# A change to a kernel

A Trainium2 kernel in raw Bass. Each change is traced through the code before it is run; then its result is given, and at the end why.

## The inputs

From the reference program:

~~~python
D_MODEL = 1024
BATCH = 1
SEQ = 1024
DEPTH = 1
GRID_W = 64
CTX_LEN = 256
D_SSD = D_MODEL
SSD_HEADDIM = 64
SSD_HEADS = D_SSD // SSD_HEADDIM
SSD_GROUPS = 4
SSD_HEADS_PER_GROUP = SSD_HEADS // SSD_GROUPS
SSD_STATE = 128
CONV_W = 5
CHUNK = 128
CONV_DIM = D_SSD + 2 * SSD_GROUPS * SSD_STATE
D_FOURIER = D_MODEL // 2
FOURIER_GROUPS = 4
FOURIER_CH = D_FOURIER // FOURIER_GROUPS
D_MIX = D_SSD + D_FOURIER
D_PROJ = D_SSD + CONV_DIM + 2 * SSD_HEADS + D_FOURIER
N_EXPERT_GROUPS = 4
EXPERTS_PER_GROUP = 8
N_EXPERTS = N_EXPERT_GROUPS * EXPERTS_PER_GROUP
TOP_K_INNER = 2
D_EXPERT = D_MODEL // 2
EXPERT_BLOCK = 128
EPS = 1e-6
SSM_WIDTH = D_MODEL // 2
SSM_GROUP_CH = 16
SSM_GROUPS = SSM_WIDTH // SSM_GROUP_CH
SSM_STATE = 64
SGU_WIDTH = D_MODEL // 2
SGU_HEADS = 8
SGU_HEAD_DIM = SGU_WIDTH // SGU_HEADS
SGU_CHUNK = 128
IN_WIDTH = SSM_WIDTH + 2 * SGU_WIDTH
N_GROUPS = 4
N_EXPERTS_2 = N_GROUPS * EXPERTS_PER_GROUP
TOP_K = 2
D_FF_EXPERT = D_MODEL // 2
def setup_inputs(seed=0):
    out = dict(first_inputs(seed))
    for name, value in second_inputs(seed + 1).items():
        if name != "x":
            out[name + "_2"] = value
    return out
def setup_inputs(seed=0):
    import zlib
    import numpy as np
    out = dict(_drawn_inputs(seed))
    spreads = {}
    factors = {}
    for name, (base, spread) in spreads.items():
        noise = np.random.default_rng([zlib.crc32(name.encode()), seed]).standard_normal(out[name].shape)
        drawn = base * np.exp(spread * noise) if base else spread * noise
        out[name] = jnp.asarray(drawn.astype(out[name].dtype))
    for name, factor in factors.items():
        out[name] = (out[name] * factor).astype(out[name].dtype)
    return out
~~~

## The kernel

This version passes the check below. Parts that the changes do not touch are left out, as marked.

~~~python
import math
from contextlib import ExitStack
import concourse.bass as bass
from concourse import mybir
P = 128
D = 1024
SEQ = 1024
T = SEQ // P
J = D // P
N_EXPERTS = 32
# ... lines 11 to 21 stand in the diff
I32 = mybir.dt.int32
U32 = mybir.dt.uint32
ALU = mybir.AluOpType
ACT = mybir.ActivationFunctionType
AX = mybir.AxisListType
def bc(ap, n, axis):
    wide = ap.unsqueeze(axis)
# ... lines 29 to 31 left out
def moe_phase(nc, tag, x_in, mod, norm_w, w_rg, b_rg, w_re, b_re, w_gate, w_up, w_down, yrows, pool_dma, keep):
    xr_dram = nc.dram_tensor(f"{tag}_xr", (SEQ, D), F32, kind="Internal").ap()
    blk_dram = nc.dram_tensor(f"{tag}_blk", (1, 4 * NPAIR), I32, kind="Internal").ap()
    x_t = x_in.rearrange("(t p) d -> t p d", p=P)
    xr_t = xr_dram.rearrange("(t p) d -> t p d", p=P)
    NE, NG = w_gate.shape[0], w_re.shape[0]
# ... lines 38 to 44 stand in the diff
            return ctx.enter_context(nc.sbuf_tensor(f"{tag}_{name}", shape, dt))
        def sem(name):
# ... lines 47 to 49 left out
        X, ident = kept("X", [P, T, D]), kept("ident", [P, P])
        gate1, gate2, ss, rstd = (kept(n, [P, T]) for n in ("gate1", "gate2", "ss", "rstd"))
        pos1, pos2 = kept("pos1", [P, T], I32), kept("pos2", [P, T], I32)
        NB = NPAIR + 2
# ... lines 54 to 66 stand in the diff
            return (gb_dram, ub_dram)[p // 2][e][p % 2] if p < 4 else db_dram[e][p - 4]
        with ExitStack() as c2:
            def sb2(name, shape, dt=F32):
                return c2.enter_context(nc.sbuf_tensor(f"{tag}_{name}", shape, dt))
# ... lines 71 to 86 left out
            iota_p = sb2("iota_p", [P, 1])
            tokf = sb2("tokf", [P, T])
            iota_s = sb2("iota_s", [P, NHI])
# ... lines 90 to 111 left out
            nbig, nsml = sb2("nbig", [P, NE]), sb2("nsml", [P, NE])
            thr = sb2("thr", [P, NE])
            onese = sb2("onese", [P, NE])
            bend, send = sb2("bend", [P, NE]), sb2("send", [P, NE])
            bst, sst = sb2("bst", [P, NE]), sb2("sst", [P, NE])
            sbase, bbase = sb2("sbase", [P, NE]), sb2("bbase", [P, NE])
            half, npair, over, gain = (sb2(n, [P, 1]) for n in ("half", "npair", "over", "gain"))
# ... lines 119 to 122 left out
            early = sb2("early", [P, NE])
# ... lines 124 to 130 stand in the diff
            ps_l = ps2("ps_l", [P, T, 64])
            ps_q = ps2("ps_q", [P, 2, 512])
            ps_r, ps_c = (ps_q[:, 0, h * T * NE:(h + 1) * T * NE].rearrange("p (t e) -> p t e", e=NE) for h in range(2))
            ps_f = ps_q[:, 1, 0:2 * NB].rearrange("p (c i) -> p c i", c=2)
            ps_e = ps_q[:, 0, 0:NB]
# ... lines 136 to 156 left out
            s_ft, s_fi, s_step, s_zero, s_spread, s_we = (sem(k) for k in ("ft", "fi", "step", "zero", "spread", "we"))
            s_st = sem("st")
            s_sr = [sem(f"sr{r}") for r in range(RXS)]
            with nc.Block() as block:
# ... lines 161 to 182 left out
                def _(pool):
# ... lines 184 to 193 left out
                    nc.gpsimd.affine_select(out=SU[:, :], in_=ones[:, :], compare_op=ALU.is_gt, fill=0.0, base=0,
                                            pattern=[[1, P]], channel_multiplier=-1).then_inc(s_const, 1)
                    nc.gpsimd.affine_select(out=ident[:, :], in_=ones[:, :], compare_op=ALU.is_equal, fill=0.0,
                                            base=0, pattern=[[1, P]], channel_multiplier=-1).then_inc(s_const, 1)
# ... lines 198 to 209 stand in the diff
                        pool.wait_ge(s_sr[r], 16 * (T // RXS))
                    pool.wait_ge(s_zero, 3)
                    pool.wait_ge(s_fi, 2)
                    nc.gpsimd.indirect_dma_start(x_a[:, :], None, xr_dram,
                                                 bass.IndirectOffsetOnAxis(ap=idx_a[:, 0:1], axis=0),
                                                 bounds_check=SEQ - 1, oob_is_err=False).then_inc(s_xb[0], 16)
                    nc.gpsimd.indirect_dma_start(x_b[:, :], None, xr_half,
                                                 bass.IndirectOffsetOnAxis(ap=idx_b[:, 0:1], axis=0),
                                                 bounds_check=2 * SEQ - 1, oob_is_err=False).then_inc(s_xb[1], 16)
# ... lines 219 to 302 left out
                def _(v):
                    n = [0]
                    def link(ins):
                        n[0] += 1
                        ins.then_inc(s_d, 1)
                        v.wait_ge(s_d, n[0])
# ... lines 309 to 350 left out
                    v.sem_inc(s_step, 1)
# ... lines 352 to 386 left out
                    n_big, n_sml = bend[:, NE - 1:NE], send[:, NE - 1:NE]
                    v.sem_inc(s_step, 1)
                    link(nc.vector.tensor_tensor(half[:, :], n_big, n_sml, ALU.add))
                    link(nc.vector.tensor_scalar(half[:, :], half[:, :], 0.5, 0.25, ALU.mult, ALU.add))
# ... lines 391 to 397 stand in the diff
                    link(nc.vector.tensor_scalar(sbase[:, :], sbase[:, :], gain[:, 0:1], over[:, 0:1], ALU.mult, ALU.add))
                    link(nc.vector.scalar_tensor_tensor(out=sbase[:, :], in0=sst[:, :], scalar=float(PAIR), in1=sbase[:, :],
                                                        op0=ALU.mult, op1=ALU.add))
                    link(nc.vector.tensor_tensor(sbase[:, :], sbase[:, :], thr[:, :], ALU.subtract))
                    link(nc.vector.tensor_scalar(bbase[:, :], bst[:, :], float(PAIR), None, ALU.mult))
                    v.sem_inc(s_step, 1)
# ... lines 404 to 414 left out
                    for Mk, pos in ((M1, pos1), (M2, pos2)):
# ... lines 416 to 422 left out
                        link(nc.vector.scalar_tensor_tensor(out=pl[:, :], in0=ph[:, :], scalar=-float(SB), in1=posf[:, :],
                                                            op0=ALU.mult, op1=ALU.add))
                        link(nc.vector.tensor_tensor(ol[:, k, :, :], bc(iota_s[:, 0:SB], T, 1), bc(pl[:, :], SB, 2), ALU.is_equal))
# ... lines 426 to 432 stand in the diff
                    link(nc.vector.tensor_scalar(upper[:, :], iota_p[:, :], SB - 0.5, 2.0 * PAD, ALU.is_gt, ALU.add))
                    v.wait_ge(s_ft, 1)
# ... lines 435 to 460 stand in the diff
    xr_dram = nc.dram_tensor(f"{tag}_xr", (SEQ, D), F32, kind="Internal").ap()
    blk_dram = nc.dram_tensor(f"{tag}_blk", (1, 4 * NPAIR), I32, kind="Internal").ap()
    out_t = x_out.rearrange("(t p) d -> t p d", p=P)
    xr_t = xr_dram.rearrange("(t p) d -> t p d", p=P)
    NE, NG = w_gate.shape[0], w_re.shape[0]
# ... lines 466 to 472 stand in the diff
            return ctx.enter_context(nc.sbuf_tensor(f"{tag}_{name}", shape, dt))
        def sem(name):
            return ctx.enter_context(nc.semaphore(f"{tag}_{name}"))
        X = sb("X", [P, T, D])
        ident = sb("ident", [P, P])
        NB = NPAIR + 2
        NHI = NB * PAIR // SB
# ... lines 480 to 486 stand in the diff
        with ExitStack() as products_only:
            mixed, mixed_bytes = alloc(products_only, tag)
        x_a, x_b = sb("xa", [P, D]), sb("xb", [P, D // 2])
# ... lines 490 to 497 stand in the diff
            return (gb_dram, ub_dram)[p // 2][e][p % 2] if p < 4 else db_dram[e][p - 4]
        with ExitStack() as c2:
            size = [4 * (D + D // 2 + 12 * WF)]
            def sb2(name, shape, dt=F32):
                size[0] += 4 * math.prod(shape[1:])
                return c2.enter_context(nc.sbuf_tensor(f"{tag}_{name}", shape, dt))
# ... lines 504 to 510 left out
            nbig, nsml, thr, bend, send, bst, sst, sbase, bbase, early = (
                sb2(n, [P, NE]) for n in ("nbig", "nsml", "thr", "bend", "send", "bst", "sst", "sbase", "bbase", "early"))
# ... lines 513 to 519 stand in the diff
            xs = sb2("xs", [P, RXS, D])
            xT = sb2("xT", [P, J, P])
# ... lines 522 to 527 left out
            iota_e, iota_p = sb2("iota_e", [P, NE]), sb2("iota_p", [P, 1])
            tokf, iota_s = sb2("tokf", [P, T]), sb2("iota_s", [P, NHI])
# ... lines 530 to 545 left out
            s_pos, s_blk, s_ft, s_fi, s_step, s_st, s_zero = (sem(k) for k in ("pos", "blk", "ft", "fi", "step", "st", "zero"))
# ... lines 547 to 551 left out
            with nc.Block() as block:
# ... lines 553 to 579 left out
                def _(pool):
# ... lines 581 to 590 left out
                    nc.gpsimd.affine_select(out=SU[:, :], in_=ones[:, :], compare_op=ALU.is_gt, fill=0.0, base=0,
                                            pattern=[[1, P]], channel_multiplier=-1).then_inc(s_const, 1)
                    nc.gpsimd.affine_select(out=ident[:, :], in_=ones[:, :], compare_op=ALU.is_equal, fill=0.0,
                                            base=0, pattern=[[1, P]], channel_multiplier=-1).then_inc(s_const, 1)
# ... lines 595 to 606 stand in the diff
                        pool.wait_ge(s_sr[r], 16 * (T // RXS))
                    pool.wait_ge(s_zero, 3)
                    pool.wait_ge(s_fi, 2)
                    nc.gpsimd.indirect_dma_start(x_a[:, :], None, xr_dram,
                                                 bass.IndirectOffsetOnAxis(ap=idx_a[:, 0:1], axis=0),
                                                 bounds_check=SEQ - 1, oob_is_err=False).then_inc(s_xb[0], 16)
                    nc.gpsimd.indirect_dma_start(x_b[:, :], None, xr_half,
                                                 bass.IndirectOffsetOnAxis(ap=idx_b[:, 0:1], axis=0),
                                                 bounds_check=2 * SEQ - 1, oob_is_err=False).then_inc(s_xb[1], 16)
# ... lines 616 to 702 left out
                def _(v):
                    n = [0]
                    def link(ins):
                        n[0] += 1
                        ins.then_inc(s_d, 1)
                        v.wait_ge(s_d, n[0])
# ... lines 709 to 785 left out
                    n_big, n_sml = bend[:, NE - 1:NE], send[:, NE - 1:NE]
                    v.sem_inc(s_step, 1)
                    link(nc.vector.tensor_tensor(half[:, :], n_big, n_sml, ALU.add))
                    link(nc.vector.tensor_scalar(half[:, :], half[:, :], 0.5, 0.25, ALU.mult, ALU.add))
# ... lines 790 to 796 stand in the diff
                    link(nc.vector.tensor_scalar(sbase[:, :], sbase[:, :], gain[:, 0:1], over[:, 0:1], ALU.mult, ALU.add))
                    link(nc.vector.scalar_tensor_tensor(out=sbase[:, :], in0=sst[:, :], scalar=float(PAIR), in1=sbase[:, :],
# ... lines 799 to 801 left out
                    v.sem_inc(s_step, 1)
# ... lines 803 to 828 left out
                    link(nc.vector.tensor_reduce(sg[:, :], eg[:, :, :], AX.X, ALU.add))
                    link(nc.vector.scalar_tensor_tensor(out=den[:, :], in0=e2[:, :], scalar=1.0, in1=sg[:, :],
# ... lines 831 to 837 stand in the diff
                    link(nc.vector.tensor_scalar(upper[:, :], iota_p[:, :], SB - 0.5, 2.0 * PAD, ALU.is_gt, ALU.add))
                    v.wait_ge(s_ft, 1)
# ... lines 840 to 865 stand in the diff
    K, R = D // P, 4
    def alloc(to, tag):
        wh, wl = (to.enter_context(nc.sbuf_tensor(f"{tag}_{n}", [P, K, D], F32R)) for n in ("wh", "wl"))
# ... lines 869 to 871 left out
    def programs(nc, tag, ctx, sem, mixed, ring, X, acc, s_mm, s_y, s_x):
# ... lines 873 to 905 left out
        def first(pe):
# ... lines 907 to 928 left out
def moe_tail(nc, tag, sem, X, x_a, ident, ss, rstd, gate1, gate2, pos1, pos2, yrows, s_ga, final_w, out_t):
    NF = D // 2
    with ExitStack() as c2:
        def sb2(name, shape, dt=F32):
            return c2.enter_context(nc.sbuf_tensor(f"{tag}_{name}", shape, dt))
# ... lines 934 to 950 left out
        with nc.Block() as block:
            @block.gpsimd
            def _(pool):
                for t in range(T):
                    if t >= GA:
                        pool.wait_ge(s_cm, t - GA + 1)
                    pool.indirect_dma_start(ya[:, t % GA, :], None, yrows,
                                            bass.IndirectOffsetOnAxis(ap=pos1[:, t:t + 1], axis=0)).then_inc(s_ga[t % GA], 16)
                    pool.indirect_dma_start(yc[:, t % GA, :], None, yrows,
                                            bass.IndirectOffsetOnAxis(ap=pos2[:, t:t + 1], axis=0)).then_inc(s_ga[t % GA], 16)
# ... lines 961 to 963 left out
                def link(ins):
                    n[0] += 1
                    ins.then_inc(s_v, 1)
                    v.wait_ge(s_v, n[0])
# ... lines 968 to 981 left out
            def _(pe):
                for _ in range(20):
                    nc.tensor.matmul(acc[:, 0, 0:P], ident[:, :], ident[:, :], start=True, stop=True)
                for t in range(T):
                    pe.wait_ge(s_a, 2 * t + 2)
                    pe.wait_ge(s_ga[t % GA], 32 * (t // GA + 1))
# ... lines 988 to 1015 left out
def expert_pairs(nc, tag, w_a, w_b, s_wa, s_wb, wide, idx_w, piece_b, NE, NF, xr_dram, xr_half, blk_dram, yrows, ident, s_xb, sem, idx_a, idx_b, x_a, x_b, g2):
    JF = NF // P
    HF = NF // 2
    WF = J // 2 * NF
    assert WF == JF // 2 * D and D == 2 * NF
    with ExitStack() as ctx:
        def sb(name, shape, dt=F32):
            return ctx.enter_context(nc.sbuf_tensor(f"{tag}_{name}", shape, dt))
        def ps(name, shape):
            return ctx.enter_context(nc.psum_tensor(f"{tag}_{name}", shape, F32))
# ... lines 1026 to 1032 stand in the diff
        hT_ah, hT_al = sb("hTah", [P, JF, P], F32R), sb("hTal", [P, JF, P], F32R)
        ring_h, ring_l = sb("ringh", [P, 2, WF], F32R), sb("ringl", [P, 2, WF], F32R)
# ... lines 1035 to 1042 left out
        s_row, s_rw = [sem(f"row{r}") for r in range(2)], [sem(f"roww{p}") for p in range(3)]
# ... lines 1044 to 1047 left out
        s_wh, s_wl, s_ring, s_xTh, s_hTl = (sem(k) for k in ("wh", "wl", "ring", "xTh", "hTl"))
        s_ya, s_yb, s_one, s_g2 = (sem(k) for k in ("yca", "ycb", "one", "g2"))
# ... lines 1050 to 1052 left out
        with nc.Block() as block:
            @block.sync
            def _(sp):
                n = pairs(sp)
                sp.sem_inc(s_used, 6)
                sp.sem_inc(s_wl, 6)
# ... lines 1059 to 1067 left out
            def _(pool):
                n = pairs(pool)
                for s in (s_xta, s_xtb):
                    pool.sem_inc(s, 1)
                def gather(turn, wait, idx, row, src, x, s_xt, r, rows):
                    pool.wait_ge(s_xt, wait + 1)
                    pool.sem_inc(s_one, 1)
                    nc.gpsimd.tensor_copy(row[:, :], idx[:, bass.ds(turn, 1)]).then_inc(s_row[r], 1)
                    pool.wait_ge(s_row[r], wait)
                    pool.sem_inc(s_one, 1)
# ... lines 1078 to 1090 stand in the diff
                    for p in range(3):
                        weights(i, p)
                    gather(i + 2, i + 2, idx_a, row_a, xr_dram, x_a, s_xta, 0, SEQ)
                pool.wait_ge(s_xb[0], 16 * n + 32)
                pool.sem_inc(s_one, 1)
                pool.wait_ge(s_xb[1], 16 * n + 16)
                pool.sem_inc(s_one, 1)
                for s in s_wa:
                    pool.wait_ge(s, 16 * n + 16)
                    pool.sem_inc(s_one, 1)
            @block.tensor
            def _(pe):
                def rows_a(turn):
                    pe.wait_ge(s_xb[0], 16 * turn + 16)
# ... lines 1105 to 1108 left out
                def rows_b(turn):
                    pe.wait_ge(s_xb[1], 16 * turn + 16)
                    pe.sem_inc(s_one, 1)
                    pe.wait_ge(s_xTa, turn + 1)
                    pe.sem_inc(s_one, 1)
# ... lines 1114 to 1116 left out
                def up_a(i, out, u):
                    for h in range(2):
# ... lines 1119 to 1124 left out
                        pe.wait_ge(s_wl, 6 * i + 2 * u + h + 7)
# ... lines 1126 to 1138 left out
                def down_a(i, h):
                    w_h, w_l = (w[:, h, :].rearrange("p (c d) -> p c d", d=D) for w in (ring_h, ring_l))
                    pe.wait_ge(s_wl, 6 * i + h + 11)
# ... lines 1142 to 1162 left out
                pe.wait_ge(s_xb[0], 16)
# ... lines 1164 to 1197 left out
            def _(act):
# ... lines 1199 to 1201 left out
                act.sem_inc(s_sila, 1)
                act.sem_inc(s_sta, 16)
# ... lines 1204 to 1222 stand in the diff
                    act.wait_ge(s_hidb, i + 1)
                    nc.scalar.activation(sil_b[:, :], ps_b[:, 0, :], ACT.Silu).then_inc(s_silb, 1)
# ... lines 1225 to 1230 stand in the diff
                    act.dma_start(y_v[i][0:P], y_a[:, :]).then_inc(s_sta, 16)
# ... lines 1232 to 1235 left out
                act.sem_inc(s_one, 1)
                act.wait_ge(s_stb, 32 * n + 32)
                act.sem_inc(s_one, 1)
            @block.vector
            def _(v):
                for s in (s_hida, s_hidb, s_hta, s_htb, s_hTb, s_ya, s_yb):
                    v.sem_inc(s, 1)
# ... lines 1243 to 1250 left out
                def low(p, h, q):
                    v.wait_ge(s_wh, q + 1)
                    nc.vector.tensor_tensor(ring_l[:, h, :], w_a[p][:, h * WF:(h + 1) * WF], ring_h[:, h, :].bitcast(F32),
                                            ALU.subtract).then_inc(s_wl, 1)
# ... lines 1255 to 1296 left out
def mod_phase(nc, rows, w, b, out):
    G3 = out.shape[1] // 512 // NQ4
    n_r = len(rows)
    R = 6
    with ExitStack() as ctx:
        cs = ctx.enter_context(nc.sbuf_tensor("mod_c", [P, n_r, J], F32))
        sg = ctx.enter_context(nc.sbuf_tensor("mod_s", [P, n_r, J], F32))
        row = ctx.enter_context(nc.sbuf_tensor("mod_r", [P, G3, 512], F32))
        ring = ctx.enter_context(nc.sbuf_tensor("mod_ring", [P, R, NQ4, 512], F32))
        acc = ctx.enter_context(nc.psum_tensor("mod_acc", [P, G3, 512], F32))
        s_w = [ctx.enter_context(nc.semaphore(f"mod_w{r}")) for r in range(R)]
        s_c, s_b, s_silu, s_mm, s_row, s_out = (ctx.enter_context(nc.semaphore(f"mod_{k}"))
# ... lines 1309 to 1350 left out
def mod_tiles(nc, ctx, parts, acc):
    R = 5
# ... lines 1353 to 1357 left out
    row = ctx.enter_context(nc.sbuf_tensor("mt_row", [P, NG, 512], F32))
    ring = ctx.enter_context(nc.sbuf_tensor("mt_ring", [P, R, NQ4, 512], F32))
    s_w = [ctx.enter_context(nc.semaphore(f"mt_w{r}")) for r in range(R)]
    s_c, s_b, s_mm, s_row, s_out = (ctx.enter_context(nc.semaphore(f"mt_{k}"))
# ... lines 1362 to 1411 left out
def mod_chunks(nc, ctx, tag, part, cs, sg, ring, macc, row, one):
    src, w, b, out = part
    R, NA, MC = ring.shape[1], macc.shape[1], ring.shape[2]
# ... lines 1415 to 1426 left out
    def weight(sp, i):
# ... lines 1428 to 1464 left out
H, G, HD, NS, CW = 16, 4, 64, 128, 5
# ... lines 1466 to 1471 left out
def mixer1_in(nc, x_t, c_t, mod, norm1, w_v, conv_w, conv_b, ssd_norm, dt_bias, a_log, ident, masks, cwb, bT, cT,
# ... lines 1473 to 1476 left out
    NCH, RO = F0 + G, 3
# ... lines 1478 to 1494 left out
    with ExitStack() as ctx:
        def sb(name, shape, dt_=F32):
            return ctx.enter_context(nc.sbuf_tensor(f"xp_{name}", shape, dt_))
# ... lines 1498 to 1516 left out
        NMC = mod_part[1].shape[1] // MC
        first = [min(J * NMC, s) for s in (0, 5, 10, 15, 20, 24, 28, 32)]
# ... lines 1519 to 1539 left out
        s_one, s_mask, s_cin, s_ct, s_cw, s_par, s_col, s_din = (
# ... lines 1541 to 1559 left out
        with nc.Block() as block:
            @block.gpsimd
            def _(pool):
                nc.gpsimd.memset(ONE[:, :], 1.0).then_inc(s_one, 1)
                nc.gpsimd.memset(zrow, 0.0).then_inc(s_zr, 1)
                pool.wait_ge(s_one, 1)
                for tile, op, sign in ((ident, ALU.is_equal, 1), (LE_, ALU.is_ge, 1), (GT, ALU.is_gt, -1),
                                       (GE, ALU.is_ge, -1), (LT, ALU.is_gt, 1)):
                    nc.gpsimd.affine_select(out=tile[:, :], in_=ONE[:, :], compare_op=op, fill=0.0, base=0,
                                            pattern=[[sign, P]], channel_multiplier=-sign).then_inc(s_mask, 1)
# ... lines 1570 to 1940 left out
    R = 3
    with ExitStack() as ctx:
        def sb(name, shape):
            return ctx.enter_context(nc.sbuf_tensor(f"ss_{name}", shape, F32))
# ... lines 1945 to 2193 left out
def fourier(nc, f_dram, fh, fl, w_four, dft, rot, mod_parts):
    C, NB = G * P, 2
    CB = C // NB
    with ExitStack() as ctx:
        def sb(name, shape):
            return ctx.enter_context(nc.sbuf_tensor(f"fo_{name}", shape, F32))
# ... lines 2200 to 2327 left out
    R = len(raw)
# ... lines 2329 to 2348 left out
    KY, KF, R, TH, RX = J, G, 4, T // 2, 3
# ... lines 2350 to 2352 left out
        def sb(name, shape, dt_=F32):
            return ctx.enter_context(nc.sbuf_tensor(f"{tag}_{name}", shape, dt_))
# ... lines 2355 to 2483 left out
def mixer1_phase(nc, x, ctx_in, mod, norm1, w_in, conv_w, conv_b, dt_bias, a_log, d_skip, ssd_norm, w_four, w_out,
# ... lines 2485 to 2493 left out
    with ExitStack() as top:
        ident = top.enter_context(nc.sbuf_tensor("x1_ident", [P, P], F32))
# ... lines 2496 to 2498 left out
            def sb(name, shape):
                return mid.enter_context(nc.sbuf_tensor(f"x1_{name}", shape, F32))
# ... lines 2501 to 2510 left out
def store(nc, tag, src, dst):
    with nc.semaphore(f"{tag}_s") as s_st:
# ... lines 2513 to 2560 left out
def merge(nc, ya_dram, gates, w_a, w_b, m_dram, ahead, X):
    with ExitStack() as ctx:
        wh, wl = (ctx.enter_context(nc.sbuf_tensor(f"mg_w{n}", [P, 3, M2, 512], F32R)) for n in "hl")
# ... lines 2564 to 2636 left out
def load(nc, tag, dst, src):
    with nc.semaphore(f"{tag}_s") as s_ld:
# ... lines 2639 to 2643 left out
def mixer2_front(nc, h_t, mod, norm1, w_in, w_gate, b_gate, a_re, a_im, b_re, b_im, c_re, c_im, d_skip, log_step,
                 w_glu, b_glu, ln_g, ln_b, sgu_w, sgu_b, combine, yrows, final_w, ya_dram, yb_dram, gates, area, ahead):
    X, ident, gate1, gate2, ss1, rstd1, pos1, pos2, s_ga = combine
# ... lines 2647 to 2649 left out
    NCH, NB = L0 + M2, G0 + 2
# ... lines 2651 to 2669 left out
    with ExitStack() as ctx:
        def sb(name, shape, dt_=F32, to=ctx):
            return to.enter_context(nc.sbuf_tensor(f"xq_{name}", shape, dt_))
# ... lines 2673 to 2728 left out
        with ExitStack() as st:
# ... lines 2730 to 2760 left out
            s_one, s_mask, s_zf, s_cin, s_ct, s_cw, s_in, s_ls, s_pp, s_par, s_col = (
# ... lines 2762 to 3485 left out
def two_blocks(nc, i, out):
    with ExitStack() as ctx:
        pool_dma = [ctx.enter_context(nc.semaphore(f"pool_dma{k}")) for k in range(2 * POOL_DMA_SEMAPHORES)]
# ... lines 3489 to 3529 left out
~~~

## The check

Each version is built for the chip and then run in the instruction-level simulator with its race detector on. The run must end, and the outputs must be finite and agree with the reference within bounds. A version can fail by a data race, a semaphore race, a deadlock, NaN or inf, wrong values, a read of memory that it has not written, or a refusal by the build. The simulator fills memory that was never written with NaN and refuses most reads of bytes that still belong to an earlier tile.

## Change 1, to the kernel above

~~~diff
--- before.py
+++ after.py
@@ -11,11 +11,12 @@
 SB = 64
 PAIR = P + SB
 NPAIR = 32
+MID = 10
 EPS = 1e-6
 NEG = -1e30
 ROUND = 1.5 * 2.0 ** 23
 TINY = 1e-37
-POOL_DMA_SEMAPHORES = 9
+POOL_DMA_SEMAPHORES = 12
 PAD = 4 * SEQ
 F32 = mybir.dt.float32
 F32R = mybir.dt.float32r
@@ -38,7 +39,7 @@
     EG = NE // NG
     NF = w_gate.shape[2]
     JF = NF // P
-    s_xb, s_ga, s_wa = pool_dma[0:2], pool_dma[2:6], pool_dma[6:9]
+    s_xb, s_ga, s_wa = pool_dma[0:2], pool_dma[2:6], pool_dma[6:12]
     xr_half = xr_dram.rearrange("s (h d) -> (s h) d", h=2)
     with ExitStack() as ctx:
         def sb(name, shape, dt=F32):
@@ -54,13 +55,13 @@
         NHI = NB * PAIR // SB
         WF = J // 2 * NF
         idx_a, idx_b = (sb(n, [P, NB], I32) for n in ("idxa", "idxb"))
-        idx_w, first = sb("idxw", [P, NB], I32), sb("first", [P, 1], I32)
+        idx_w, first = sb("idxw", [P, NB, 2], I32), sb("first", [P, 2], I32)
         x_a, x_b = sb("xa", [P, D]), sb("xb", [P, D // 2])
         w_a = [sb(f"wa{p}", [P, 2 * WF]) for p in range(3)]
         w_b = [sb(f"wb{p}", [P, WF]) for p in range(6)]
         s_wb = [sem(f"wb{p}") for p in range(6)]
-        wide = [w.rearrange("e (p j) f -> (e p) (j f)", j=J) for w in (w_gate, w_up)]
-        wide.append(w_down.rearrange("e (p c) d -> (e p) (c d)", c=JF))
+        wide = [w.rearrange("e (p h j) f -> (e p h) (j f)", h=2, j=J // 2) for w in (w_gate, w_up)]
+        wide.append(w_down.rearrange("e (p h c) d -> (e p h) (c d)", h=2, c=JF // 2))
         gb_dram, ub_dram = (w.rearrange("e (h p j) f -> e h p (j f)", h=2, j=J // 2) for w in (w_gate, w_up))
         db_dram = w_down.rearrange("e (h p c) d -> e h p (c d)", h=2, c=2)
         def piece_b(e, p):
@@ -124,7 +125,8 @@
             later = sb2("later", [P, 1])
             isbig, upper = sb2("isbig", [P, 1]), sb2("upper", [P, 1])
             spread, weight, again = (sb2(n, [P, NB]) for n in ("spread", "weight", "again"))
-            filled = sb2("filled", [P, 1])
+            filled, room, hole, closed, past = (sb2(n, [P, 1]) for n in ("filled", "room", "hole", "closed", "past"))
+            behind, empty = sb2("behind", [P, NE]), sb2("empty", [P, NB])
             idf = sb2("idf", [P, 4])
             ids = sb2("ids", [P, 4], I32)
             ps_t = ps2("ps_t", [P, 2, J, P])
@@ -198,12 +200,13 @@
                     pool.wait_ge(s_wr, 32)
                     nc.gpsimd.tensor_copy(wr[:, :, 0:NG], wrg[:, :, :]).then_inc(s_wrc, 1)
                     nc.gpsimd.tensor_copy(wr[:, :, NG:NG + NE].rearrange("p j (g e) -> p g j e", g=NG), wre[:, :, :, :]).then_inc(s_wrc, 1)
-                    nc.gpsimd.iota(first[:, :], [[0, 1]], base=0, channel_multiplier=1).then_inc(s_zero, 1)
+                    nc.gpsimd.iota(first[:, :], [[1, 2]], base=0, channel_multiplier=2).then_inc(s_zero, 1)
                     pool.wait_ge(s_xs, T)
                     pool.wait_ge(s_zero, 1)
                     for p in range(3):
-                        nc.gpsimd.indirect_dma_start(w_a[p][:, :], None, wide[p],
-                                                     bass.IndirectOffsetOnAxis(ap=first[:, 0:1], axis=0)).then_inc(s_wa[p], 16)
+                        for h in range(2):
+                            nc.gpsimd.indirect_dma_start(w_a[p][:, h * WF:(h + 1) * WF], None, wide[p],
+                                                         bass.IndirectOffsetOnAxis(ap=first[:, h:h + 1], axis=0)).then_inc(s_wa[2 * p + h], 16)
                     nc.gpsimd.memset(x_a[:, :], 0.0).then_inc(s_zero, 1)
                     nc.gpsimd.memset(x_b[:, :], 0.0).then_inc(s_zero, 1)
                     for r in range(RXS):
@@ -391,7 +394,15 @@
                     link(nc.vector.tensor_scalar(half[:, :], half[:, :], ROUND, None, ALU.add))
                     link(nc.vector.tensor_scalar(half[:, :], half[:, :], -ROUND, None, ALU.add))
                     link(nc.vector.tensor_tensor(npair[:, :], half[:, :], n_big, ALU.max))
-                    link(nc.vector.tensor_tensor(over[:, :], n_big, npair[:, :], ALU.subtract))
+                    link(nc.vector.tensor_tensor(room[:, :], npair[:, :], n_big, ALU.subtract))
+                    link(nc.vector.tensor_scalar(behind[:, :], bst[:, :], float(MID), None, ALU.is_ge))
+                    link(nc.vector.scalar_tensor_tensor(out=bst[:, :], in0=behind[:, :], scalar=room[:, 0:1], in1=bst[:, :],
+                                                        op0=ALU.mult, op1=ALU.add))
+                    link(nc.vector.tensor_tensor(behind[:, :], behind[:, :], nbig[:, :], ALU.mult))
+                    link(nc.vector.tensor_reduce(hole[:, :], behind[:, :], AX.X, ALU.add))
+                    link(nc.vector.tensor_tensor(hole[:, :], n_big, hole[:, :], ALU.subtract))
+                    link(nc.vector.tensor_tensor(closed[:, :], hole[:, :], room[:, :], ALU.add))
+                    link(nc.vector.tensor_tensor(over[:, :], hole[:, :], npair[:, :], ALU.subtract))
                     link(nc.vector.tensor_scalar(over[:, :], over[:, :], float(PAIR), None, ALU.mult))
                     link(nc.vector.tensor_scalar(gain[:, :], over[:, :], -1.0, float(P), ALU.mult, ALU.add))
                     link(nc.vector.tensor_scalar(sbase[:, :], sst[:, :], npair[:, 0:1], None, ALU.is_lt))
@@ -426,7 +437,12 @@
                         nc.vector.tensor_tensor(oh[:, k, :, :], bc(iota_s[:, :], T, 1), bc(ph[:, :], NHI, 2), ALU.is_equal)
                         nc.vector.tensor_tensor(ol[:, k, :, :], ol[:, k, :, :], bc(tokf[:, :], SB, 2), ALU.mult).then_inc(s_pos, 1)
                         v.wait_ge(s_pos, k + 1)
-                    link(nc.vector.tensor_scalar(early[:, :], bend[:, :], iota_p[:, 0:1], None, ALU.is_le))
+                    link(nc.vector.tensor_scalar(past[:, :], iota_p[:, :], closed[:, 0:1], -1.0, ALU.is_ge, ALU.mult))
+                    link(nc.vector.scalar_tensor_tensor(out=isbig[:, :], in0=iota_p[:, :], scalar=hole[:, 0:1], in1=past[:, :],
+                                                        op0=ALU.is_lt, op1=ALU.subtract))
+                    link(nc.vector.scalar_tensor_tensor(out=past[:, :], in0=past[:, :], scalar=room[:, 0:1], in1=iota_p[:, :],
+                                                        op0=ALU.mult, op1=ALU.add))
+                    link(nc.vector.tensor_scalar(early[:, :], bend[:, :], past[:, 0:1], None, ALU.is_le))
                     link(nc.vector.tensor_reduce(idf[:, 0:1], early[:, :], AX.X, ALU.add))
                     link(nc.vector.tensor_scalar(early[:, :], send[:, :], iota_p[:, 0:1], None, ALU.is_le))
                     link(nc.vector.tensor_reduce(idf[:, 1:2], early[:, :], AX.X, ALU.add))
@@ -435,26 +451,31 @@
                     nc.vector.tensor_scalar(idx_a[:, :], ps_f[:, 0, :], float(PAD), None, ALU.add).then_inc(s_fi, 1)
                     nc.vector.tensor_scalar(idx_b[:, :], ps_f[:, 1, :], 2.0, upper[:, 0:1], ALU.mult, ALU.add).then_inc(s_fi, 1)
                     link(nc.vector.tensor_scalar(later[:, :], iota_p[:, :], npair[:, 0:1], None, ALU.add))
-                    link(nc.vector.tensor_tensor(later[:, :], later[:, :], n_big, ALU.subtract))
+                    link(nc.vector.tensor_tensor(later[:, :], later[:, :], hole[:, :], ALU.subtract))
                     link(nc.vector.tensor_scalar(early[:, :], send[:, :], later[:, 0:1], None, ALU.is_le))
                     link(nc.vector.tensor_reduce(idf[:, 3:4], early[:, :], AX.X, ALU.add))
-                    link(nc.vector.tensor_tensor(isbig[:, :], iota_p[:, :], n_big, ALU.is_lt))
                     link(nc.vector.tensor_tensor(idf[:, 0:1], idf[:, 0:1], idf[:, 3:4], ALU.subtract))
                     link(nc.vector.scalar_tensor_tensor(out=idf[:, 0:1], in0=idf[:, 0:1], scalar=isbig[:, 0:1], in1=idf[:, 3:4],
                                                         op0=ALU.mult, op1=ALU.add))
-                    link(nc.vector.tensor_scalar(idf[:, 0:2], idf[:, 0:2], float(NE - 1), None, ALU.min))
+                    link(nc.vector.tensor_scalar(idf[:, 1:2], idf[:, 1:2], float(NE - 1), None, ALU.min))
                     link(nc.vector.tensor_copy(idf[:, 2:3], npair[:, :]))
                     nc.vector.tensor_copy(ids[:, :], idf[:, :]).then_inc(s_blk, 1)
                     nc.vector.tensor_scalar(spread[:, :], ident[:, 0:NB], idf[:, 0:1], None, ALU.mult).then_inc(s_spread, 1)
                     v.wait_ge(s_we, 1)
                     link(nc.vector.tensor_scalar(weight[:, :], ps_e, float(P), iota_p[:, 0:1], ALU.mult, ALU.add))
                     link(nc.vector.tensor_tensor(again[:, 1:NB], weight[:, 1:NB], weight[:, 0:NB - 1], ALU.is_equal))
-                    link(nc.vector.tensor_scalar(filled[:, :], n_sml, n_big, npair[:, 0:1], ALU.add, ALU.subtract))
-                    link(nc.vector.tensor_tensor(filled[:, :], filled[:, :], n_big, ALU.max))
+                    link(nc.vector.tensor_scalar(filled[:, :], n_sml, npair[:, 0:1], 0.0, ALU.subtract, ALU.max))
+                    link(nc.vector.tensor_tensor(filled[:, :], filled[:, :], hole[:, :], ALU.add))
                     link(nc.vector.scalar_tensor_tensor(out=again[:, 1:NB], in0=iota_s[:, 1:NB], scalar=filled[:, 0:1],
                                                         in1=again[:, 1:NB], op0=ALU.is_ge, op1=ALU.add))
-                    link(nc.vector.scalar_tensor_tensor(out=idx_w[:, 1:NB], in0=again[:, 1:NB], scalar=8.0 * NE * P,
+                    link(nc.vector.scalar_tensor_tensor(out=again[:, 1:NB], in0=iota_s[:, 1:NB], scalar=npair[:, 0:1],
+                                                        in1=again[:, 1:NB], op0=ALU.is_ge, op1=ALU.add))
+                    link(nc.vector.tensor_scalar(empty[:, :], iota_s[:, 0:NB], closed[:, 0:1], None, ALU.is_ge))
+                    link(nc.vector.tensor_tensor(again[:, 1:NB], again[:, 1:NB], empty[:, 1:NB], ALU.subtract))
+                    link(nc.vector.scalar_tensor_tensor(out=weight[:, 1:NB], in0=again[:, 1:NB], scalar=8.0 * NE * P,
                                                         in1=weight[:, 1:NB], op0=ALU.mult, op1=ALU.add))
+                    for h in range(2):
+                        nc.vector.tensor_scalar(idx_w[:, 1:NB, h], weight[:, 1:NB], 2.0, float(h), ALU.mult, ALU.add).then_inc(s_fi, 1)
         expert_pairs(nc, tag, w_a, w_b, s_wa, s_wb, wide, idx_w, piece_b, NE, NF, xr_dram, xr_half, blk_dram, yrows, ident, s_xb, sem, idx_a, idx_b, x_a, x_b, mod[5 * D:6 * D])
     return X, ident, gate1, gate2, ss, rstd, pos1, pos2, s_ga
 def mixed_moe(nc, tag, mix, mod, norm_w, w_rg, b_rg, w_re, b_re, w_gate, w_up, w_down, final_w, x_out, yrows, pool_dma):
@@ -466,7 +487,7 @@
     EG = NE // NG
     NF = w_gate.shape[2]
     JF = NF // P
-    s_xb, s_ga, s_wa = pool_dma[0:2], pool_dma[2:6], pool_dma[6:9]
+    s_xb, s_ga, s_wa = pool_dma[0:2], pool_dma[2:6], pool_dma[6:12]
     xr_half = xr_dram.rearrange("s (h d) -> (s h) d", h=2)
     with ExitStack() as ctx:
         def sb(name, shape, dt=F32):
@@ -480,7 +501,7 @@
         gate1, gate2, ss, rstd = (sb(n, [P, T]) for n in ("gate1", "gate2", "ss", "rstd"))
         pos1, pos2 = sb("pos1", [P, T], I32), sb("pos2", [P, T], I32)
         idx_a, idx_b = (sb(n, [P, NB], I32) for n in ("idxa", "idxb"))
-        idx_w, first = sb("idxw", [P, NB], I32), sb("first", [P, 1], I32)
+        idx_w, first = sb("idxw", [P, NB, 2], I32), sb("first", [P, 2], I32)
         WF = J // 2 * NF
         RXS = 4
         alloc, programs = mix
@@ -490,8 +511,8 @@
         w_a = [sb(f"wa{p}", [P, 2 * WF]) for p in range(3)]
         w_b = [sb(f"wb{p}", [P, WF]) for p in range(6)]
         s_wb = [sem(f"wb{p}") for p in range(6)]
-        wide = [w.rearrange("e (p j) f -> (e p) (j f)", j=J) for w in (w_gate, w_up)]
-        wide.append(w_down.rearrange("e (p c) d -> (e p) (c d)", c=JF))
+        wide = [w.rearrange("e (p h j) f -> (e p h) (j f)", h=2, j=J // 2) for w in (w_gate, w_up)]
+        wide.append(w_down.rearrange("e (p h c) d -> (e p h) (c d)", h=2, c=JF // 2))
         gb_dram, ub_dram = (w.rearrange("e (h p j) f -> e h p (j f)", h=2, j=J // 2) for w in (w_gate, w_up))
         db_dram = w_down.rearrange("e (h p c) d -> e h p (c d)", h=2, c=2)
         def piece_b(e, p):
@@ -513,7 +534,8 @@
             half, npair, over, gain, later, isbig, upper = (
                 sb2(n, [P, 1]) for n in ("half", "npair", "over", "gain", "later", "isbig", "upper"))
             spread, weight, again = (sb2(n, [P, NB]) for n in ("spread", "weight", "again"))
-            filled = sb2("filled", [P, 1])
+            filled, room, hole, closed, past = (sb2(n, [P, 1]) for n in ("filled", "room", "hole", "closed", "past"))
+            behind, empty = sb2("behind", [P, NE]), sb2("empty", [P, NB])
             idf, ids = sb2("idf", [P, 4]), sb2("ids", [P, 4], I32)
             if mixed_bytes > size[0]:
                 sb2("pad", [P, (mixed_bytes - size[0]) // 4])
@@ -595,12 +617,13 @@
                     pool.wait_ge(s_wr, 32)
                     nc.gpsimd.tensor_copy(wr[:, :, 0:NG], wrg[:, :, :]).then_inc(s_wrc, 1)
                     nc.gpsimd.tensor_copy(wr[:, :, NG:NG + NE].rearrange("p j (g e) -> p g j e", g=NG), wre[:, :, :, :]).then_inc(s_wrc, 1)
-                    nc.gpsimd.iota(first[:, :], [[0, 1]], base=0, channel_multiplier=1).then_inc(s_zero, 1)
+                    nc.gpsimd.iota(first[:, :], [[1, 2]], base=0, channel_multiplier=2).then_inc(s_zero, 1)
                     pool.wait_ge(s_mm, LAST)
                     pool.wait_ge(s_zero, 1)
                     for p in range(3):
-                        nc.gpsimd.indirect_dma_start(w_a[p][:, :], None, wide[p],
-                                                     bass.IndirectOffsetOnAxis(ap=first[:, 0:1], axis=0)).then_inc(s_wa[p], 16)
+                        for h in range(2):
+                            nc.gpsimd.indirect_dma_start(w_a[p][:, h * WF:(h + 1) * WF], None, wide[p],
+                                                         bass.IndirectOffsetOnAxis(ap=first[:, h:h + 1], axis=0)).then_inc(s_wa[2 * p + h], 16)
                     nc.gpsimd.memset(x_a[:, :], 0.0).then_inc(s_zero, 1)
                     nc.gpsimd.memset(x_b[:, :], 0.0).then_inc(s_zero, 1)
                     for r in range(RXS):
@@ -790,7 +813,15 @@
                     link(nc.vector.tensor_scalar(half[:, :], half[:, :], ROUND, None, ALU.add))
                     link(nc.vector.tensor_scalar(half[:, :], half[:, :], -ROUND, None, ALU.add))
                     link(nc.vector.tensor_tensor(npair[:, :], half[:, :], n_big, ALU.max))
-                    link(nc.vector.tensor_tensor(over[:, :], n_big, npair[:, :], ALU.subtract))
+                    link(nc.vector.tensor_tensor(room[:, :], npair[:, :], n_big, ALU.subtract))
+                    link(nc.vector.tensor_scalar(behind[:, :], bst[:, :], float(MID), None, ALU.is_ge))
+                    link(nc.vector.scalar_tensor_tensor(out=bst[:, :], in0=behind[:, :], scalar=room[:, 0:1], in1=bst[:, :],
+                                                        op0=ALU.mult, op1=ALU.add))
+                    link(nc.vector.tensor_tensor(behind[:, :], behind[:, :], nbig[:, :], ALU.mult))
+                    link(nc.vector.tensor_reduce(hole[:, :], behind[:, :], AX.X, ALU.add))
+                    link(nc.vector.tensor_tensor(hole[:, :], n_big, hole[:, :], ALU.subtract))
+                    link(nc.vector.tensor_tensor(closed[:, :], hole[:, :], room[:, :], ALU.add))
+                    link(nc.vector.tensor_tensor(over[:, :], hole[:, :], npair[:, :], ALU.subtract))
                     link(nc.vector.tensor_scalar(over[:, :], over[:, :], float(PAIR), None, ALU.mult))
                     link(nc.vector.tensor_scalar(gain[:, :], over[:, :], -1.0, float(P), ALU.mult, ALU.add))
                     link(nc.vector.tensor_scalar(sbase[:, :], sst[:, :], npair[:, 0:1], None, ALU.is_lt))
@@ -831,7 +862,12 @@
                                                         op0=ALU.add, op1=ALU.mult))
                     link(nc.vector.reciprocal(gate1[:, :], den[:, :]))
                     link(nc.vector.tensor_tensor(gate2[:, :], gate1[:, :], e2[:, :], ALU.mult))
-                    link(nc.vector.tensor_scalar(early[:, :], bend[:, :], iota_p[:, 0:1], None, ALU.is_le))
+                    link(nc.vector.tensor_scalar(past[:, :], iota_p[:, :], closed[:, 0:1], -1.0, ALU.is_ge, ALU.mult))
+                    link(nc.vector.scalar_tensor_tensor(out=isbig[:, :], in0=iota_p[:, :], scalar=hole[:, 0:1], in1=past[:, :],
+                                                        op0=ALU.is_lt, op1=ALU.subtract))
+                    link(nc.vector.scalar_tensor_tensor(out=past[:, :], in0=past[:, :], scalar=room[:, 0:1], in1=iota_p[:, :],
+                                                        op0=ALU.mult, op1=ALU.add))
+                    link(nc.vector.tensor_scalar(early[:, :], bend[:, :], past[:, 0:1], None, ALU.is_le))
                     link(nc.vector.tensor_reduce(idf[:, 0:1], early[:, :], AX.X, ALU.add))
                     link(nc.vector.tensor_scalar(early[:, :], send[:, :], iota_p[:, 0:1], None, ALU.is_le))
                     link(nc.vector.tensor_reduce(idf[:, 1:2], early[:, :], AX.X, ALU.add))
@@ -840,26 +876,31 @@
                     nc.vector.tensor_scalar(idx_a[:, :], ps_f[:, 0, :], float(PAD), None, ALU.add).then_inc(s_fi, 1)
                     nc.vector.tensor_scalar(idx_b[:, :], ps_f[:, 1, :], 2.0, upper[:, 0:1], ALU.mult, ALU.add).then_inc(s_fi, 1)
                     link(nc.vector.tensor_scalar(later[:, :], iota_p[:, :], npair[:, 0:1], None, ALU.add))
-                    link(nc.vector.tensor_tensor(later[:, :], later[:, :], n_big, ALU.subtract))
+                    link(nc.vector.tensor_tensor(later[:, :], later[:, :], hole[:, :], ALU.subtract))
                     link(nc.vector.tensor_scalar(early[:, :], send[:, :], later[:, 0:1], None, ALU.is_le))
                     link(nc.vector.tensor_reduce(idf[:, 3:4], early[:, :], AX.X, ALU.add))
-                    link(nc.vector.tensor_tensor(isbig[:, :], iota_p[:, :], n_big, ALU.is_lt))
                     link(nc.vector.tensor_tensor(idf[:, 0:1], idf[:, 0:1], idf[:, 3:4], ALU.subtract))
                     link(nc.vector.scalar_tensor_tensor(out=idf[:, 0:1], in0=idf[:, 0:1], scalar=isbig[:, 0:1], in1=idf[:, 3:4],
                                                         op0=ALU.mult, op1=ALU.add))
-                    link(nc.vector.tensor_scalar(idf[:, 0:2], idf[:, 0:2], float(NE - 1), None, ALU.min))
+                    link(nc.vector.tensor_scalar(idf[:, 1:2], idf[:, 1:2], float(NE - 1), None, ALU.min))
                     link(nc.vector.tensor_copy(idf[:, 2:3], npair[:, :]))
                     nc.vector.tensor_copy(ids[:, :], idf[:, :]).then_inc(s_blk, 1)
                     nc.vector.tensor_scalar(spread[:, :], ident[:, 0:NB], idf[:, 0:1], None, ALU.mult).then_inc(s_spread, 1)
                     v.wait_ge(s_we, 1)
                     link(nc.vector.tensor_scalar(weight[:, :], ps_e, float(P), iota_p[:, 0:1], ALU.mult, ALU.add))
                     link(nc.vector.tensor_tensor(again[:, 1:NB], weight[:, 1:NB], weight[:, 0:NB - 1], ALU.is_equal))
-                    link(nc.vector.tensor_scalar(filled[:, :], n_sml, n_big, npair[:, 0:1], ALU.add, ALU.subtract))
-                    link(nc.vector.tensor_tensor(filled[:, :], filled[:, :], n_big, ALU.max))
+                    link(nc.vector.tensor_scalar(filled[:, :], n_sml, npair[:, 0:1], 0.0, ALU.subtract, ALU.max))
+                    link(nc.vector.tensor_tensor(filled[:, :], filled[:, :], hole[:, :], ALU.add))
                     link(nc.vector.scalar_tensor_tensor(out=again[:, 1:NB], in0=iota_s[:, 1:NB], scalar=filled[:, 0:1],
                                                         in1=again[:, 1:NB], op0=ALU.is_ge, op1=ALU.add))
-                    link(nc.vector.scalar_tensor_tensor(out=idx_w[:, 1:NB], in0=again[:, 1:NB], scalar=8.0 * NE * P,
+                    link(nc.vector.scalar_tensor_tensor(out=again[:, 1:NB], in0=iota_s[:, 1:NB], scalar=npair[:, 0:1],
+                                                        in1=again[:, 1:NB], op0=ALU.is_ge, op1=ALU.add))
+                    link(nc.vector.tensor_scalar(empty[:, :], iota_s[:, 0:NB], closed[:, 0:1], None, ALU.is_ge))
+                    link(nc.vector.tensor_tensor(again[:, 1:NB], again[:, 1:NB], empty[:, 1:NB], ALU.subtract))
+                    link(nc.vector.scalar_tensor_tensor(out=weight[:, 1:NB], in0=again[:, 1:NB], scalar=8.0 * NE * P,
                                                         in1=weight[:, 1:NB], op0=ALU.mult, op1=ALU.add))
+                    for h in range(2):
+                        nc.vector.tensor_scalar(idx_w[:, 1:NB, h], weight[:, 1:NB], 2.0, float(h), ALU.mult, ALU.add).then_inc(s_fi, 1)
         expert_pairs(nc, tag, w_a, w_b, s_wa, s_wb, wide, idx_w, piece_b, NE, NF, xr_dram, xr_half, blk_dram, yrows, ident, s_xb, sem, idx_a, idx_b, x_a, x_b, mod[5 * D:6 * D])
         moe_tail(nc, tag, sem, X, x_a, ident, ss, rstd, gate1, gate2, pos1, pos2, yrows, s_ga, final_w, out_t)
 def mixed_output(nc, m_dram, w_v, x_rows, gate):
@@ -1026,7 +1067,7 @@
         xT_ah, xT_al = sb("xTah", [P, J, P], F32R), sb("xTal", [P, J, P], F32R)
         xT_b = sb("xTb", [P, J // 2, P])
         row_a, row_b = (sb(n, [P, 1], I32) for n in ("rowa", "rowb"))
-        row_w = [sb(f"roww{p}", [P, 1], I32) for p in range(3)]
+        row_w = [sb(f"roww{p}", [P, 1, 2], I32) for p in range(3)]
         sil_a, sil_b = sb("sila", [P, NF]), sb("silb", [P, HF])
         hid_a, hid_b = sb("hida", [P, NF]), sb("hidb", [P, HF])
         hT_b = sb("hTb", [P, JF // 2, P])
@@ -1078,13 +1119,20 @@
                     pool.indirect_dma_start(x[:, :], None, src, bass.IndirectOffsetOnAxis(ap=row[:, :], axis=0),
                                             bounds_check=rows - 1, oob_is_err=False).then_inc(s_xb[r], 16)
                 def weights(i, p):
-                    pool.wait_ge(s_wl, 6 * i + 2 * p + 8)
+                    pool.wait_ge(s_wl, 6 * i + 2 * p + 7)
                     pool.sem_inc(s_one, 1)
-                    nc.gpsimd.tensor_copy(row_w[p][:, :], idx_w[:, bass.ds(i + 1, 1)]).then_inc(s_rw[p], 1)
+                    pool.wait_ge(s_wa[2 * p + 1], 16 * i + 16)
+                    pool.sem_inc(s_one, 1)
+                    nc.gpsimd.tensor_copy(row_w[p][:, :, :], idx_w[:, bass.ds(i + 1, 1), :]).then_inc(s_rw[p], 1)
                     pool.wait_ge(s_rw[p], i + 1)
                     pool.sem_inc(s_one, 1)
-                    pool.indirect_dma_start(w_a[p][:, :], None, wide[p], bass.IndirectOffsetOnAxis(ap=row_w[p][:, :], axis=0),
-                                            bounds_check=NE * P - 1, oob_is_err=False).then_inc(s_wa[p], 16)
+                    for h in range(2):
+                        if h == 1:
+                            pool.wait_ge(s_wl, 6 * i + 2 * p + 8)
+                            pool.sem_inc(s_one, 1)
+                        pool.indirect_dma_start(w_a[p][:, h * WF:(h + 1) * WF], None, wide[p],
+                                                bass.IndirectOffsetOnAxis(ap=row_w[p][:, 0, h:h + 1], axis=0),
+                                                bounds_check=2 * NE * P - 1, oob_is_err=False).then_inc(s_wa[2 * p + h], 16)
                 gather(1, 1, idx_a, row_a, xr_dram, x_a, s_xta, 0, SEQ)
                 with pool.Fori(0, n) as i:
                     gather(i + 1, i + 1, idx_b, row_b, xr_half, x_b, s_xtb, 1, 2 * SEQ)
@@ -1204,19 +1252,19 @@
                 act.sem_inc(s_stb, 32)
                 def high(p, h):
                     nc.scalar.activation(ring_h[:, h, :], w_a[p][:, h * WF:(h + 1) * WF], ACT.Copy).then_inc(s_wh, 1)
-                act.wait_ge(s_wa[0], 16)
                 for h in range(2):
+                    act.wait_ge(s_wa[h], 16)
                     high(0, h)
                 n = pairs(act)
                 with act.Fori(0, n) as i:
-                    act.wait_ge(s_wa[1], 16 * i + 16)
                     for h in range(2):
+                        act.wait_ge(s_wa[2 + h], 16 * i + 16)
                         act.wait_ge(s_ring, 6 * i + h + 1)
                         high(1, h)
                     act.wait_ge(s_hida, i + 1)
                     nc.scalar.activation(sil_a[:, :], ps_ga[:, :], ACT.Silu).then_inc(s_sila, 1)
-                    act.wait_ge(s_wa[2], 16 * i + 16)
                     for h in range(2):
+                        act.wait_ge(s_wa[4 + h], 16 * i + 16)
                         act.wait_ge(s_ring, 6 * i + h + 3)
                         high(2, h)
                     act.wait_ge(s_used, 6 * i + 10)
@@ -1225,6 +1273,7 @@
                     act.wait_ge(s_wa[0], 16 * i + 32)
                     act.wait_ge(s_ring, 6 * i + 5)
                     high(0, 0)
+                    act.wait_ge(s_wa[1], 16 * i + 32)
                     act.wait_ge(s_ring, 6 * i + 6)
                     high(0, 1)
                     act.wait_ge(s_ya, i + 2)
~~~

### Trace

**Step 1. The hunks in order.**
- Constants: `MID = 10`; `POOL_DMA_SEMAPHORES` goes from 9 to 12.
- `moe_phase`: `s_wa` becomes `pool_dma[6:12]`.
- `idx_w` becomes [P, NB, 2] and `first` [P, 2]; `wide` rows become half-rows, index `(e p h)`.
- New small tiles: `room, hole, closed, past, behind, empty`.
- Pool: new `iota`; six first gathers into halves of `w_a[p]`, on `s_wa[2*p+h]`.
- Vector: `room, hole, closed`; `bst` shifted; `over` taken from `hole`.
- Vector: `past`, `isbig` moved up; `early` taken from `past`.
- Vector: `later`, `filled`, `again`; clamp dropped on `idf[:, 0:1]`; `weight` rewritten; two `idx_w` writes on `s_fi`.
- `mixed_moe`: the same seven hunks.
- `expert_pairs`: `row_w` becomes [P, 1, 2]; `weights` gathers per half.
- Scalar: `s_wa` waits per half.

**Step 2. Gather shapes.** NF = 512, J = 8, JF = 4, WF = 2048. A gate row `(e p h)` holds 4·512 = 2048 elements, and a down row holds 2·1024 = 2048; both equal WF. The old row (e, p) held `(j f)` with j = 4h + j', so its half h is the new row 2(128e + p) + h. The `iota` gives 2p + h, which is expert 0. `idx_w = 2*weight + h` matches. Rows number 8192 and `bounds_check` is 8191. The skip offset 2·32768 lies beyond the bound, and all values stay below 2^24.

**Step 3. `s_wa` counts.** Each of the six semaphores gets 16 from the first gather and 16 per trip, one DMA in flight each.
- Scalar trip i waits `16*i + 16` on `s_wa[2..5]`, the load issued in pool trip i−1.
- It waits `16*i + 32` on `s_wa[0]` and `s_wa[1]`, the load of pool trip i.
- The pool tail waits `16*n + 16` on all six, which equals 1 + n loads.

The counts agree.

**Step 4. Overwriting a half of `w_a[p]`.** `s_wl` starts at 6, and `low` number q leaves it at 7 + q. The order of `high` calls gives q = 6i + 2p + h for the half holding slot i. Trip 0, p = 0: h = 0 waits 7 (q = 0 done), h = 1 waits 8 (q = 1 done). Trip 5, p = 2: waits 41 and 42, for q = 34 and 35. `low` begins with `v.wait_ge(s_wh, q + 1)`, so the scalar read of that half is complete as well. Both readers are ordered before the write.

**Step 5. Overwriting `row_w[p]`.** Can the copy in trip i overwrite indices that the gathers of trip i−1 still read?
- The h = 0 gather of trip i−1: `s_wl >= 6i+2p+7` implies `low`, hence `high`, hence the scalar wait on `s_wa[2p]` for that load.
- The h = 1 gather: `pool.wait_ge(s_wa[2 * p + 1], 16 * i + 16)` is its completion. That semaphore cannot pass the value before this trip issues its own h = 1 gather.

The gathers read `row_w` after `pool.wait_ge(s_rw[p], i + 1)`. The register slice `idx_w[:, bass.ds(i + 1, 1), :]` reads two int32 values, at columns 1 to n ≤ 32 of 34, all written.

**Step 6. Deadlock?** Pool trip i, p = 0, waits for the lows of slot i. These follow `high(0, ·)` at the end of scalar trip i−1, which needs only loads of pool trip i−1. For p = 1 and p = 2 the highs of scalar trip i also need loads of trip i−1. Every new pool wait leads back to loads of pool trip i−1, so no cycle forms.

**Step 7. `s_fi` and `idx_w`.** `s_fi` now reaches 4. `pool.wait_ge(s_fi, 2)` could be met by the wrong increments only if the third could arrive before the second. Between them stand many `link` waits, and all four come from the vector engine's in-order queue; the first two are `idx_a` and `idx_b`. The two `idx_w` writes take disjoint elements and read `weight` after its `link`. No wait for `s_fi >= 4` is printed. The reader is the pool copy in `expert_pairs`, a later `nc.Block()`. The writes now carry their increments but nothing waits on them inside the block, where the old write had a `link`. The order rests on the block boundary, whose code is not printed. The first read also follows `s_wl >= 7`, an increment by a later vector instruction.

**Step 8. Vector ordering.** Every new instruction except those two is linked. `past` is written before `isbig` reads it, then rewritten in place. `bst` is now written in place, and the printed `bbase` line reads it afterwards. `behind`, `hole`, `closed` and `empty` are written before their first reads. All operands are SBUF tiles starting at partition 0, and the pointer scalars are fp32.

**Step 9. Slot layout, by example.** The lines making `bend`, `bst` and `nbig` are left out; the names and `n_big = bend[:, NE-1:NE]` give cumulative ends and starts. Take n_big = 14, n_sml = 26, one big block per expert.
- npair = max(round(20.25), 14) = 20, room = 6.
- Experts with `bst >= 10` hold 4 blocks, so hole = 10 and closed = 16; their `bst` moves to 16..19.
- Overflow small blocks s = 20..25: `over` = (10 − 20)·192, so the base is (s − 10)·192, slots 10..15.
- `later` = slot + 20 − 10 gives s = 20 at slot 10, the inverse.
- `isbig` = (slot < 10) + (slot ≥ 16). `past` = slot − 6 beyond 16, so slot 16 maps to block 10.
- filled = 6 + 10 = 16.

Since npair ≥ (n_big + n_sml)/2, the overflow never exceeds room. With n_big ≤ 10, hole = n_big and closed = npair, which is the old layout. Experts without big blocks add nothing to `hole`.

**Step 10. The skip count `again`.** It is eq + [≥ filled] + [≥ npair] − [≥ closed]. Since filled ≤ closed ≤ npair, it is never negative. Filled slots get eq, the empty range gets at least 1, shifted big slots get eq, and slots from npair on get at least 1. Could the first shifted slot wrongly skip because it equals an empty neighbour whose weights were never loaded? An empty slot has `later >= n_sml`, so its id counts all 32 `send` values and is 32. With the clamp gone, 32 equals no real expert, and the load happens. The dropped clamp serves this case.

**Step 11. Other readers of the unclamped id.** `ids[:, 0]` goes to `blk_dram`. After the first slot, the a side takes weights only through `idx_w`, where id 32 is out of bounds and `oob_is_err=False` skips it while the count stays 16. The b side id `idf[:, 1:2]` keeps its clamp. The sync lines that read `blk_dram` are left out. An empty slot computes its a rows on stale, finite weights, and no `pos` points at those rows.

**Step 12. Resources.** SBUF grows by about 0.5 KiB per partition, and `sb2` in `mixed_moe` counts its share into `size`. Semaphores grow by 6 (`2 * POOL_DMA_SEMAPHORES`); the total cannot be formed from the printed lines.

**Step 13. Weighing.** No printed line yields a fault. The riskiest new access is the earlier overwrite of `row_w[p]` and of half 0 of `w_a[p]`, closed by `pool.wait_ge(s_wa[2 * p + 1], 16 * i + 16)` and by the chain through `s_wl`. The remaining exposure is the unlinked `idx_w` writes, the extra `s_fi` increments and the semaphore total. The version is expected to pass.

Verdict before the run: it passes the check (chance of passing: 77 in 100).

### Result

The version passed the check.

## Why change 1 passed

A near version failed with a data race:

~~~text
RaceCondition: Single-core race (core 0)
WRITE(m1_roww0) without proper synchronization with prior op READ(m1_roww0) that updates pool_dma7 to 32, but this WRITE only waited on pool_dma7 >= 16.
Prior Instruction I-8025 :  PL DMACopy out=[dt.float32@m1_wa0_set+2048:[[4096, 128], [1, 2048]]] in=[dt.float32@in_w_eg_dram_set:[[2048, 8192], [1, 2048]], dt.int32@m1_roww0_set+1:[[2, 128], [1, 1]], R[Pool_val_8191_8023]] queue=qPoolDynamic mode=Copy oob_is_err=False cce_op=AluOpType.bypass single_packet=False ant_dge_precooked=False  update:S[pool_dma7]+=16
[cut]
~~~

From that version to this one:

~~~diff
--- before.py
+++ after.py
@@ -1121,4 +1121,6 @@
                 def weights(i, p):
                     pool.wait_ge(s_wl, 6 * i + 2 * p + 7)
+                    pool.sem_inc(s_one, 1)
+                    pool.wait_ge(s_wa[2 * p + 1], 16 * i + 16)
                     pool.sem_inc(s_one, 1)
                     nc.gpsimd.tensor_copy(row_w[p][:, :, :], idx_w[:, bass.ds(i + 1, 1), :]).then_inc(s_rw[p], 1)
~~~

The riskiest place is the rewrite of `row_w[p]` in `weights`. The index tile has two readers per trip, the h = 0 and h = 1 gathers, and the first wait was lowered to `pool.wait_ge(s_wl, 6 * i + 2 * p + 7)`. That count covers `low` for half 0 only, so through `high` it proves only that the `s_wa[2 * p]` load has finished. In the kernel before the change, the wait at `+ 8` covered the single gather on `s_wa[p]`.

The near version lacked `pool.wait_ge(s_wa[2 * p + 1], 16 * i + 16)`. The message names the pair: the write of `m1_roww0` against the gather into `m1_wa0_set+2048` that reads `m1_roww0_set+1` and takes `pool_dma7`, which is `s_wa[1]`, to 32. That is the h = 1 gather of trip 0 (16 from the first load, plus 16). The copy of trip 1 knew only 16; the added line waits for 16·1 + 16 = 32.

The rule comes from the message: the race detector counts a DMA's read of its index tile as finished only at its completion count. The Trainium skill (DMA: Bandwidth & Descriptors) says likewise that completion orders DMAs, not a shared queue. A chip run is not run.

The trace in hindsight. Step 5 decided it: it separated the two gathers and closed the h = 1 reader with `pool.wait_ge(s_wa[2 * p + 1], 16 * i + 16)`, the line the near version lacked. Step 1 miscounts: the diff has eight hunks in `mixed_moe`, not seven, since the `idx_w` and `wide` edits stand apart there. Step 4's numbering of `low`, step 7's block boundary, step 9's meaning of `bst` and `bend`, and step 11's readers of `blk_dram` rested on left-out lines. The result settles the semaphore total and SBUF space for the build. In the simulator only, it settles the unlinked `idx_w` writes, the extra `s_fi` increments, and the slot layout for these inputs; other routings are not run.

To carry over. When one indirect DMA is split into several that share an index tile and a wait is moved earlier, check that the next write of that tile is ordered after the completion semaphore of every one of those DMAs, not only the first.
